# A change to a kernel

A Trainium2 kernel in Tile. Each change is traced through the code before it is run; then its result is given, and at the end why.

## The inputs

From the reference program:

~~~python
D_MODEL = 1024
BATCH = 1
SEQ = 512
DEPTH = 2
N_MIXERS = 2
N_SSD_LAYERS = (DEPTH + 1) // 2
N_HGRN_LAYERS = DEPTH // 2
SSD_EXPAND = 2
SSD_D_INNER = SSD_EXPAND * D_MODEL
SSD_HEAD_DIM = 64
SSD_N_HEADS = SSD_D_INNER // SSD_HEAD_DIM
SSD_N_GROUPS = 4
SSD_HEADS_PER_GROUP = SSD_N_HEADS // SSD_N_GROUPS
SSD_D_STATE = 128
SSD_CONV_WIDTH = 4
SSD_CHUNK = 128
SSD_BC_DIM = SSD_N_GROUPS * SSD_D_STATE
SSD_CONV_DIM = SSD_D_INNER + 2 * SSD_BC_DIM
SSD_IN_DIM = SSD_D_INNER + SSD_CONV_DIM + SSD_N_HEADS
HGRN_EXPAND = 128
HGRN_N_HEADS = D_MODEL // HGRN_EXPAND
HGRN_HEAD_V = D_MODEL // HGRN_N_HEADS
HGRN_CHUNK = 64
HGRN_IN_DIM = 4 * D_MODEL
D_FF = 4 * D_MODEL
PLE_DIM = 256
DEEPNORM_ALPHA = (2.0 * DEPTH) ** 0.25
DEEPNORM_BETA = (8.0 * DEPTH) ** -0.25
LN_EPS = 1e-5
RMS_EPS = 1e-5
kernel_name = "hybrid_ssd_hgrn2_deepnorm_trunk"
~~~

The reference program's inputs, by name, type and shape:

~~~text
x: float32 [1, 512, 1024]
p: float32 [2, 1, 512, 256]
ssd_w_in: float32 [1, 1024, 5152]
ssd_conv_w: float32 [1, 4, 3072]
ssd_conv_b: float32 [1, 3072]
ssd_dt_bias: float32 [1, 32]
ssd_a_log: float32 [1, 32]
ssd_d: float32 [1, 32]
ssd_norm_w: float32 [1, 2048]
ssd_w_out: float32 [1, 2048, 1024]
hgrn_w_in: float32 [1, 1024, 4096]
hgrn_lower_bounds: float32 [1, 1024]
hgrn_norm_w: float32 [1, 128]
hgrn_w_out: float32 [1, 1024, 1024]
ln_g: float32 [2, 2, 1024]
ln_b: float32 [2, 2, 1024]
mlp_w1: float32 [2, 1024, 4096]
mlp_w2: float32 [2, 4096, 1024]
ple_w_proj: float32 [2, 256, 1024]
ple_w_gate: float32 [2, 1024, 1024]
~~~

## The kernel

This version passes the check below. Parts that the changes do not touch are left out, as marked.

~~~python
from contextlib import ExitStack, nullcontext
import numpy as np
import concourse.bass as bass
from concourse import mybir
from concourse._compat import with_exitstack
F32 = mybir.dt.float32
F32R = mybir.dt.float32r
U8 = mybir.dt.uint8
AF = mybir.ActivationFunctionType
ALU = mybir.AluOpType
PSUM = bass.MemoryType.PSUM
P = 128
T = 512
NCH = 4
D = 1024
DI = 2048
NG = 4
FF = 4096
PLE = 256
ALPHA = 4.0 ** 0.25
EPS = 1e-5
LEAD = 100
RAWS = 3
FIRST = 1000
SOON = 40
EARLY = 60
PERIODS = ("TTTTTTTT",) + 3 * ("TTQTQTQTQTQTQTQ",) + ("QQQQQQQ",)
SUMS = (60, 300, 300, 300)
JOBS = "q2 q3 q4 q5 v2 q6 q7 v3 o".split()
FILL = (2.94, 1.15, 1.35, 1.95, 2.22)
VALUE_SUMS = 60
STEPS, PAIR4 = (2.0, 2.0, 1.4, 1.33), (2.65, 1.5, 1.25, 1.33)
AHEAD = 6.0
LAST = 0.78
CONSTS = dict(ident=P, triu=P, eps=1, convw=96, convb=24, dskip=16, snw=16, dtc=2, hlb=8, hnw=1)
@with_exitstack
def trunk(ctx: ExitStack, tc, a):
    nc = tc.nc
    pool = lambda name, bufs, **kw: ctx.enter_context(tc.tile_pool(name=name, bufs=bufs, **kw))
    cpool = pool("consts", 1)
    raws = pool("raws", RAWS)
    whip = pool("whip", 6)
    wlop = pool("wlop", 6)
    b8 = pool("b8", 9)
    accp = pool("accp", 1)
    w4 = pool("w4", 2)
    sm = pool("sm", 2)
    pad = pool("pad", 1)
    psj = pool("psj", 4, space=PSUM)
    pst = pool("pst", 1, space=PSUM)
    psy = pool("psy", 1, space=PSUM)
    psm = pool("psm", 1, space=PSUM)
    uid = [0]
    def nm(s):
        uid[0] += 1
        return f"{s}_{uid[0]}"
    def mk(p, shape, tag, dt=F32, **kw):
        return p.tile(list(shape), dt, tag=tag, name=nm(tag), **kw)
    def f32(t):
        return t.bitcast(F32)
    two = dict(xs=2, sz=2, cv=2, cm=2, cbm=2)
    mlp = dict(r=8, blk=2, sg=2)
    bufs = dict(ssd=dict(two, xs=4, sz=4, y=2, xdt=2, ecs=2, ss=2), mlp0=mlp, hgrn=dict(two, xs=4, sz=4, cv=4, y=2, pv=2, btok=2, sc=2, scb=2, qd=2), mlp1=mlp)
    phase = []
    def begin(name):
        if phase:
            phase[1].__exit__(None, None, None)
            phase.clear()
        phase.append(tc.tile_pool(name=name, bufs=1, reuse_waits="tile"))
        phase.append(phase[0].__enter__())
        phase.reverse()
        phase.append(bufs[name])
    def tmp(tag, shape, dt=F32):
        return mk(phase[0], shape, tag, dt, bufs=phase[2].get(tag, 1))
    def bank(p, tag):
        return mk(p, [P, T], tag)
    def bc(ap, axis, n):
        v = ap.unsqueeze(axis)
        shape = list(v.shape)
        shape[axis] = n
        return v.to_broadcast(shape)
    def unit(src, lead=LEAD, after=None):
        n = src.shape[1]
        with tc.high_priority(offset=lead):
            raw = mk(raws, [P, 1024], "raw")
            nc.sync.dma_start(raw[:, :n], src)
        return split(raw[:, :n], lead, after)
    def split(f, lead=LEAD, after=None):
        n = f.shape[1]
        with tc.high_priority(offset=lead):
            hi = mk(whip, [P, 1024], "whi", F32R)
            nc.scalar.copy(hi[:, :n], f)
            lo = mk(wlop, [P, 1024], "wlo", F32R)
            with behind(after):
                nc.vector.tensor_sub(lo[:, :n], f, f32(hi[:, :n]))
        return hi, lo
    def mm3(out, sh, sl, mh, ml, start, stop, **kw):
        nc.tensor.matmul(out, sh, mh, start=start, stop=False, **kw)
        nc.tensor.matmul(out, sh, ml, start=False, stop=False, **kw)
        return nc.tensor.matmul(out, sl, mh, start=False, stop=stop, **kw)
    class Split:
        def __init__(self, n):
            self.hi = [mk(b8, [P, 4, T], "b8", F32R) for _ in range((n + 3) // 4)]
            self.lo = [mk(b8, [P, 4, T], "b8", F32R) for _ in range((n + 3) // 4)]
        def h(self, k, sl=slice(0, T)):
            return self.hi[k // 4][:, k % 4, sl]
        def l(self, k, sl=slice(0, T)):
            return self.lo[k // 4][:, k % 4, sl]
    def project(src, xs, ps, m=P, tok=slice(0, T)):
        hi, lo = src
        for k in range(8):
            c = slice(k * m, (k + 1) * m)
            mm3(ps[:m, tok], hi[:, c], lo[:, c], xs.h(k, tok), xs.l(k, tok), k == 0, k == 7)
    nc.gpsimd.memset(mk(pad, [P, 16], "pad"), 0.0)
    begin("ssd")
    acc = mk(accp, [P, NCH, D], "acc")
    with tc.high_priority(offset=FIRST):
        zero = nc.const_aps.tensor(0.0, (P, 1), F32)
        ps = bank(psm, "pm")
        for _ in range(4):
            nc.tensor.matmul(ps[:, :256], zero.to_broadcast([P, P]), zero.to_broadcast([P, 256]), start=True, stop=True)
    x_s = Split(8)
    four = [(mk(whip, [P, 2, T], "whi", F32R), mk(wlop, [P, 2, T], "wlo", F32R)) for _ in range(4)]
    with tc.high_priority(offset=FIRST):
        slots = [acc[:, k, :].rearrange("p (a t) -> p a t", a=2) for k in range(4)]
        slots += [mk(w4, [P, 2, T], "ab"[k % 2]) for k in range(4)]
        for k in range(8):
            nc.sync.dma_start(slots[k], a["xw"][k])
            if k == 3:
                dtw = mk(raws, [P, 1024], "raw")
                nc.sync.dma_start(dtw[:, :256], a["wdt"])
        for k in range(8):
            hi, lo = (v[:, k % 2, :] for v in four[k // 2])
            (nc.scalar.copy if k else nc.vector.tensor_copy)(x_s.h(k), slots[k][:, 0, :])
            nc.vector.tensor_sub(x_s.l(k), slots[k][:, 0, :], f32(x_s.h(k)))
            for i in range(0, T, T if k else 256):
                cs = slice(i, i + (T if k else 256))
                nc.scalar.copy(hi[:, cs], slots[k][:, 1, cs])
                nc.vector.tensor_sub(lo[:, cs], slots[k][:, 1, cs], f32(hi[:, cs]))
    cst = mk(cpool, [P, sum(CONSTS.values())], "cst")
    nc.sync.dma_start(cst, a["cst"])
    cols, at = {}, 0
    for name, n in CONSTS.items():
        cols[name] = cst[:, at : at + n]
        at += n
    ident, triu, eps = cols["ident"], cols["triu"], cols["eps"]
    convw = cols["convw"].rearrange("p (i k) -> p i k", k=4)
    convb, dskip, snw, hlb, hnw = (cols[n] for n in ("convb", "dskip", "snw", "hlb", "hnw"))
    dtc = cols["dtc"]
    ones = tmp("cm", [P, P])
    nc.gpsimd.memset(ones, 1.0)
    one = mk(cpool, [P, 1], "one")
    nc.gpsimd.memset(one, 1.0)
    ones_s = mk(cpool, [P, 64], "ones_s")
    nc.gpsimd.memset(ones_s, 1.0 / 512)
    def ln_params(i):
        g = mk(w4, [P, D], "a")
        b = mk(w4, [P, D], "b")
        nc.sync.dma_start(g, a["ln"][2 * i : 2 * i + 1, :].to_broadcast([P, D]))
        nc.sync.dma_start(b, a["ln"][2 * i + 1 : 2 * i + 2, :].to_broadcast([P, D]))
        return g, b
    def layer_norm(i, c, gb, sums=None):
        src = acc[:, c, :]
        mv = mk(sm, [P, 2], "lnmv")
        sd = mk(sm, [P, 1], "lnsd")
        if sums is None:
            st = mk(sm, [P, 2, 6], "lnst")
            for h in range(2):
                nc.vector.bn_stats(st[:, h, :], src[:, h * 512 : (h + 1) * 512])
            nc.vector.bn_aggr(mv, st.rearrange("p a b -> p (a b)"))
            nc.scalar.activation(sd, mv[:, 1:2], AF.Sqrt, bias=eps)
        else:
            sq = mk(sm, [P, 2], "lnsq")
            nc.vector.tensor_scalar(mv[:, 0:1], sums[:, c, 0:1], sums[:, c, 1:2], -1.0 / D, ALU.add, ALU.mult)
            for h in range(2):
                nc.scalar.activation(
                    tmp("cbm" if i == 2 else "sg", [P, T]), src[:, h * 512 : (h + 1) * 512], AF.Square, bias=mv[:, 0:1], accum_out=sq[:, h : h + 1]
                )
            nc.vector.tensor_add(mv[:, 1:2], sq[:, 0:1], sq[:, 1:2])
            nc.scalar.activation(sd, mv[:, 1:2], AF.Sqrt, scale=1.0 / D, bias=eps)
        rs = mk(sm, [P, 1], "lnrs")
        nc.vector.reciprocal(rs, sd)
        shift = ALU.subtract if sums is None else ALU.add
        nc.vector.scalar_tensor_tensor(src, src, mv[:, 0:1], gb[0], shift, ALU.mult)
        nc.vector.scalar_tensor_tensor(src, src, rs, gb[1], ALU.mult, ALU.add)
    turned_last = []
    def behind(ins):
        return tc.issue_after(ins.ins) if ins is not None else nullcontext()
    def transpose_split(src, dst, c, apart, keep=None):
        sl = slice(c * P, (c + 1) * P)
        for q in range(2):
            pt = bank(psm, "pm") if (c == 3 if keep is not None else apart and q) else bank(pst, "pt")
            for j in range(4):
                k = 4 * q + j
                nc.tensor.transpose(pt[:, j * P : (j + 1) * P], src[:, k * P : (k + 1) * P], ident)
            v = pt.rearrange("p (j t) -> p j t", j=4)
            h = dst.hi[q][:, :, sl]
# ... lines 198 to 202 left out
            yield
    def out_part(units, n, xs, c, h, first, scale, last=False, sums=None):
        sl = slice(c * P, (c + 1) * P)
        ps = bank(psj, "pj")
# ... lines 207 to 211 left out
        with tc.high_priority(offset=SOON if last else 0):
# ... lines 213 to 218 left out
            else:
                nc.vector.tensor_add(d, ps, d)
    def out_project(w, xs, first, after=None, turned=None, sums=None, scale=None):
        if after is not None:
            units = [unit(w[i]) for i in range(4)]
# ... lines 224 to 234 left out
    def norm(i, keep=None):
        gb = ln_params(i)
        h_s = Split(8)
        sums = mk(sm, [P, NCH, 2], "lnsum") if i else None
        def chunk(c):
            with tc.high_priority(offset=LEAD if c == 3 and i % 2 == 0 else 0 if c > 1 and i == 1 else SOON):
                layer_norm(i, c, gb, sums)
        return h_s, chunk, lambda c: transpose_split(acc[:, c, :], h_s, c, c == 3 and i % 2 == 0, keep), sums
    def half_blocks(blk, z0, z1, p):
        ks = slice(2 * p, 2 * p + 2)
        a11, a12, a21, a22 = z0[:, :, 256:], z1[:, :, 256:], z0[:, :, :256], z1[:, :, :256]
        def put(name, f):
            hi, lo = blk[name][:, 0, ks, :], blk[name][:, 1, ks, :]
            nc.scalar.copy(hi, f)
            nc.vector.tensor_sub(lo, f, f32(hi))
# ... lines 250 to 259 left out
        put("s4", a12)
    def weight_sums(w, lead, after=None, queue=nc.gpsimd):
        t = [None] * 4
        for i in (2, 1, 3, 0):
            t[i] = [tmp("r", [P, 1024]) for _ in range(2)]
        def load(i, u, src):
            queue.dma_start(t[i][u], src)
        with tc.high_priority(offset=lead):
# ... lines 268 to 281 left out
    def block_product(w, blk, lead, first, after=None, turns=None, sums=None, low=None):
        t1, t2, t3, t4 = weight_sums(w, lead, after=low)
        seen = set() if first else {(i, j) for i in range(2) for j in range(2)}
        banks = {}
        def product(x, f, name, start, i, j, turns=None):
# ... lines 287 to 290 left out
            for c in range(2):
                ps = banks[name][c]
                sl = slice(c * P, (c + 1) * P)
                for k in range(4):
                    hi, lo = us[k // 2]
                    ks = slice((k % 2) * 512, (k % 2 + 1) * 512)
                    w_ = hi[:, ks], lo[:, ks]
                    mm3(ps, t[:, 0, k, sl], t[:, 1, k, sl], *w_, start and k == 0, k == 3, skip_group_check=True)
                    if turns and (c, k) in ((0, 3), (1, 1)):
                        next(turns)
                d = acc[:, 2 - 2 * i + c, j * 512 : (j + 1) * 512]
                with tc.high_priority(offset=SOON if after else 0):
                    if after and f in (w[1][0], t1, t4, w[1][1]):
                        nc.vector.tensor_tensor_reduce(
                            d, ps, d, 1.0, 0.0, ALU.add, ALU.add, sums[:, 2 - 2 * i + c, j : j + 1]
                        )
                    elif (i, j) in seen:
                        nc.vector.tensor_add(d, ps, d)
                    else:
                        nc.vector.scalar_tensor_tensor(d, d, ALPHA, ps, ALU.mult, ALU.add)
            seen.add((i, j))
        p1 = lambda: product("a11", w[0][0], "x", True, 0, 0)
        p2 = lambda: product("a12", w[1][0], "z", True, 0, 0)
        p6 = lambda: product("s2", t2, "x", False, 1, 0)
        p7 = lambda: product("s3", t3, "y", True, 1, 1)
        p5 = lambda: product("s1", t1, "x", False, 1, 1)
        p4 = lambda: product("a22", t4, "y", False, 1, 0)
        p3 = lambda: product("s4", w[1][1], "x", False, 0, 1, turns)
        for f in (p1, p7, p6, p4, p5, p2, p3) if after else (p1, p2, p6, p7, p5, p4, p3):
            f()
            if after and f is p5:
                after(0), after(1)
            if after and f is p3:
                after(2), after(3)
            yield
    def last_gate(wp, wg, h_s, p_s, kept, turned):
        t3, t1, t2, t4 = (tmp("r", [P, 1024]) for _ in range(4))
        with tc.high_priority(offset=SOON):
            nc.gpsimd.dma_start(t3, wg[4])
            nc.gpsimd.dma_start(t1, wg[4])
            nc.gpsimd.dma_start(t3, wg[5], accum_op=ALU.add)
            nc.gpsimd.dma_start(t1, wg[0], accum_op=ALU.add)
            nc.gpsimd.dma_start(t2, t3)
            nc.gpsimd.dma_start(t2, wg[0], accum_op=ALU.add)
            nc.gpsimd.dma_start(t4, t2)
            nc.gpsimd.dma_start(t4, wg[1], accum_op=ALU.add)
        pairs = [mk(b8, [P, 2, 4, 256], "b8", F32R) for _ in range(2)]
        cells = [mk(b8, [P, 4, T], "b8") for _ in range(3)] + [tmp("blk", [P, 4, T])]
        cell = lambda n: cells[n // 4][:, n % 4, :]
        tok = lambda c: slice(c * P, (c + 1) * P)
        def proj(ps, c, pu, cs=slice(0, T)):
            for k in range(2):
                ks = slice(k * 512 + cs.start, k * 512 + cs.stop)
                mm3(ps[:, cs], p_s[0][:, k, tok(c)], p_s[1][:, k, tok(c)], pu[0][:, ks], pu[1][:, ks], k == 0, k == 1)
        def negated(src):
            with tc.high_priority(offset=LEAD):
                raw = mk(raws, [P, 1024], "raw")
                nc.sync.dma_start(raw, src)
                hi = mk(whip, [P, 1024], "whi", F32R)
                nc.scalar.activation(hi, raw, AF.Copy, scale=-1.0)
                lo = mk(wlop, [P, 1024], "wlo", F32R)
                nc.vector.scalar_tensor_tensor(lo, raw, -1.0, f32(hi), ALU.mult, ALU.subtract)
            return hi, lo
        def direct(i, q):
            return lambda k, u: (h_s.h(2 * q + k, tok(2 * i + u)), h_s.l(2 * q + k, tok(2 * i + u)))
        def summed(n):
            t, ks = pairs[n // 2], 2 * (n % 2)
            return lambda k, u: (t[:, 0, ks + k, tok(u)], t[:, 1, ks + k, tok(u)])
        def part(ps, x, w, u, start, stop=True):
            for k in range(2):
                ks = slice(k * 512, (k + 1) * 512)
                mm3(ps, *x(k, u), w[0][:, ks], w[1][:, ks], start and k == 0, stop and k == 1, skip_group_check=True)
        def rest(ps, c, us, start):
            for k in range(4, 8):
                ks = slice((k % 2) * 512, (k % 2 + 1) * 512)
                hi, lo = us[k // 2 - 2]
                ins = mm3(ps, h_s.h(k, tok(c)), h_s.l(k, tok(c)), hi[:, ks], lo[:, ks], start and k == 4, k == 7, skip_group_check=True)
            return ins
        def final(c, h, g, pp, pin=None):
            sg = tmp("sg", [P, T])
            with behind(pin):
                nc.scalar.activation(sg, g, AF.Sigmoid, scale=-1.0 if h else 1.0)
            for ps, cs in pp:
                if callable(ps):
                    ps = ps()
                nc.vector.tensor_mul(sg[:, cs], ps[:, cs], sg[:, cs])
                fs = slice(h * 512 + cs.start, h * 512 + cs.stop)
                nc.vector.tensor_add(acc[:, c, fs], sg[:, cs], acc[:, c, fs])
                nc.sync.dma_start(a["out"][tok(c), fs], acc[:, c, fs])
        whole = slice(0, T)
        pu = unit(wp[0])
        b11 = unit(wg[0])
        turns = turned(1)
        b21 = unit(wg[1], SOON)
        us = [unit(wg[n], SOON) for n in (2, 3)]
        for c in range(NCH):
            ps = bank(psj, "pj")
            proj(ps, c, pu)
            nc.scalar.copy(cell(c), ps)
            if c in (1, 2):
                next(turns)
        x = [bank(psy, "py%d" % u) for u in range(2)]
        for u in range(2):
            part(x[u], direct(0, 0), b11, u, True)
            nc.scalar.copy(cell(4 + u), x[u])
        t3 = split(t3, SOON)
        turns = [turned(2), turned(3)]
        for u in range(2):
            z = bank(psj, "pj")
            next(turns[0])
            part(z, direct(0, 1), b21, u, True, False)
            next(turns[1])
            rest(z, u, us, False)
            nc.vector.tensor_add(cell(4 + u), z, cell(4 + u))
        a11, a12, a21, a22 = (kept[:, i, 2 * q : 2 * q + 2, :] for i in range(2) for q in range(2))
        def put(n, f):
            t, ks = pairs[n // 2], slice(2 * (n % 2), 2 * (n % 2) + 2)
            ins = nc.scalar.copy(t[:, 0, ks, :], f)
            nc.vector.tensor_sub(t[:, 1, ks, :], f, f32(t[:, 0, ks, :]))
            return ins
        with tc.high_priority(offset=LEAD):
            nc.vector.tensor_sub(a22, a22, a21)
            nc.vector.tensor_sub(a21, a11, a21)
            put(0, a21)
            nc.vector.scalar_tensor_tensor(a11, a22, -1.0, a11, ALU.mult, ALU.subtract)
            pin = put(1, a11)
            put(2, a22)
            nc.vector.scalar_tensor_tensor(a12, a12, -1.0, a11, ALU.mult, ALU.subtract)
            put(3, a12)
        raw = mk(raws, [P, 1024], "raw")
        pu = mk(w4, [P, 1024], "a", F32R), mk(w4, [P, 1024], "b", F32R)
        with tc.high_priority(offset=LEAD):
            nc.sync.dma_start(raw, wp[1])
            nc.scalar.copy(pu[0], raw)
# ... lines 425 to 431 left out
        t2, t4, t1 = split(t2), split(t4), split(t1)
# ... lines 433 to 458 left out
        ins = rest(x[1], 1, us, False)
        def piece(p, tag, cs):
            def make():
                ps = bank(p, tag)
                with behind(ins):
                    proj(ps, 1, pu, cs)
                return ps
            return make, cs
        final(1, 1, x[1], [piece(psj, "pj", slice(0, 256)), piece(psm, "pm", slice(256, 512))])
    def mlp_and_gate(layer, h_s, last):
# ... lines 469 to 517 left out
                next(tiles if op == "T" else products)
# ... lines 519 to 523 left out
        def turn(h, c):
            sl = slice(c * P, (c + 1) * P)
            pt = bank(pst, "pt")
            for j in range(4):
                nc.tensor.transpose(pt[:, j * P : (j + 1) * P], acc[:, c, h * 512 + j * P : h * 512 + (j + 1) * P], ident)
            v = pt.rearrange("p (j t) -> p j t", j=4)
            hh = x_n.hi[h][:, :, sl]
            nc.scalar.copy(hh, v)
            nc.scalar.copy(rows[c // 2][:, h, :, c % 2 * P : (c % 2 + 1) * P], v)
            nc.vector.tensor_sub(x_n.lo[h][:, :, sl], v, f32(hh))
        pps = {}
        def proj(c, pu):
            ps = pps[c] = bank(*((psj, "pj") if c > 1 and pps else (psy, "py%d" % (c % 2))))
            sl = slice(c * P, (c + 1) * P)
            for k in range(2):
                ks = slice(k * 512, (k + 1) * 512)
                mm3(ps, p_s[0][:, k, sl], p_s[1][:, k, sl], pu[0][:, ks], pu[1][:, ks], k == 0, k == 1)
# ... lines 541 to 568 left out
        return x_n, rows, late
    def values4(xs, rows, late):
        w = [[[a["whvg"][4 * j + 2 * i + u] for u in range(2)] for j in range(2)] for i in range(2)]
        t1, t2, t3, t4 = weight_sums(w, VALUE_SUMS)
        a11, a12, a21, a22 = (rows[i][:, j] for i in range(2) for j in range(2))
        res = [[mk(w4, [P, 2, T], "ab"[i]) for i in range(2)] for _ in range(2)]
        def put(f):
            t = mk(b8, [P, 2, 4, 256], "b8", F32R)
            nc.scalar.copy(t[:, 0], f)
            nc.vector.tensor_sub(t[:, 1], f, f32(t[:, 0]))
            return lambda k, c: tuple(t[:, i, k, c * P : (c + 1) * P] for i in range(2))
        def part(i, j):
            sl = lambda c: slice((2 * i + c) * P, (2 * i + c + 1) * P)
            return lambda k, c: (xs.h(4 * j + k, sl(c)), xs.l(4 * j + k, sl(c)))
        def product(x, us, banks, start, drain):
            for c in range(2):
                for k in range(4):
                    hi, lo = us[k // 2]
                    ks = slice(k % 2 * T, (k % 2 + 1) * T)
                    mm3(banks[c], *x(k, c), hi[:, ks], lo[:, ks], start and k == 0, k == 3, skip_group_check=True)
                with tc.high_priority(offset=SOON):
                    drain(c, banks[c])
        def first(i, j):
            return lambda c, ps: nc.scalar.copy(res[j][i][:, c], ps)
        def more(i, j):
            return lambda c, ps: nc.vector.tensor_add(res[j][i][:, c], ps, res[j][i][:, c])
# ... lines 595 to 597 left out
        with tc.high_priority(offset=EARLY):
# ... lines 599 to 620 left out
    ps = bank(psj, "pj")
# ... lines 622 to 672 left out
    def dt_tail():
        pt = bank(pst, "pt")
        for i, src in enumerate((dt, cs, wt)):
            nc.tensor.transpose(pt[:, i * P : (i + 1) * P], src, ident)
        t = mk(cpool, [P, 3, NCH, 32], "toks")
        nc.vector.tensor_copy(t, pt[:, : 3 * P].rearrange("p (i c h) -> p i c h", i=3, c=NCH))
        return t[:, 0], t[:, 2], t[:, 1]
    def conv_silu(ps, i, out):
        cv = tmp("cv", [P, T])
        nc.scalar.activation(cv, ps, AF.Identity, scale=convw[:, i, 3:4], bias=convb[:, i : i + 1])
        for k in range(3):
            d = 3 - k
            nc.vector.scalar_tensor_tensor(cv[:, d:], ps[:, : T - d], convw[:, i, k : k + 1], cv[:, d:], ALU.mult, ALU.add)
        nc.scalar.activation(out, cv, AF.Silu)
    wssd = a["wssd"]
    def projected(i):
        if i < 4:
            return first[i]
        ps = bank(psj, "pj")
        project(unit(wssd[i - 4]), x_s, ps)
        return ps
    def bc_group(g):
        bcm = []
        for which in range(2):
            ps = projected(10 * g + which)
            t = tmp(("bm", "cm")[which], [P, T])
            conv_silu(ps, 16 + 4 * which + g, t)
            bcm.append(t)
        return bcm
    def bc_prep(bcm, first):
        bm, cm = bcm
        pt = bank(psy, "py1") if first else bank(pst, "pt")
        for c in range(3):
            nc.tensor.transpose(pt[:, c * P : (c + 1) * P], bm[:, c * P : (c + 1) * P], ident)
        btok = tmp("btok", [P, 3, P])
        copied = nc.scalar.copy(btok, pt[:, : 3 * P].rearrange("p (c n) -> p c n", c=3))
        pc = bank(psy, "py0")
        for c in range(NCH):
            sl = slice(c * P, (c + 1) * P)
            nc.tensor.matmul(pc[:, sl], bm[:, sl], cm[:, sl], start=True, stop=True)
        cbm = tmp("cbm", [P, T])
        nc.vector.tensor_mul(
            cbm.rearrange("p (c l) -> p c l", c=NCH), pc.rearrange("p (c l) -> p c l", c=NCH), bc(triu, 1, NCH)
        )
        return copied, btok, cbm, cm
    toks = []
    def xz(j):
        ps = projected(10 * (j // 4) + 2 + 2 * (j % 4))
        xs = tmp("xs", [P, T])
        conv_silu(ps, j, xs)
        if j == 1:
            toks.extend(dt_tail())
        ps = projected(10 * (j // 4) + 3 + 2 * (j % 4))
        sz = tmp("sz", [P, T])
        nc.scalar.activation(sz, ps, AF.Silu)
        return xs, sz
    def core(j, xs, sz, y, toks, btok, cbm, cm, ss=None, other=None, decays=None):
        dt_tok, w_tok, cs_tok = toks
        csb = mk(w4, [P, 2, T], "a")
        nc.sync.dma_start(csb, bass.AP(tensor=csd.tensor, offset=csd.offset + 2 * j * T, ap=[[0, P], [T, 2], [1, T]]))
        pt = bank(pst, "pt")
        for c in range(NCH):
            nc.tensor.transpose(pt[:, c * P : (c + 1) * P], xs[:, c * P : (c + 1) * P], ident)
        xdt = tmp("xdt", [P, 8, 64])
        v = pt.rearrange("p (c h q) -> p (c h) q", c=NCH, h=2)
        xdt4 = xdt.rearrange("p (c h) q -> p c h q", c=NCH)
        hs = slice(2 * j, 2 * j + 2)
        ptv = pt.rearrange("p (c h q) -> p c h q", c=NCH, h=2)
        xw = tmp("xw", [P, 3, 2, 64])
        nc.vector.tensor_mul(xw, ptv[:, 0:3], bc(w_tok[:, 0:3, hs], 3, 64))
        nc.vector.tensor_mul(xdt4, ptv, bc(dt_tok[:, :, hs], 3, 64))
        pst_ = bank(psm, "pm")
        for c in range(3):
            nc.tensor.matmul(
                pst_[:, c * P : (c + 1) * P], btok[:, c, :], xw[:, c].rearrange("p h q -> p (h q)"), start=True, stop=True
            )
        cd = mk(sm, [P, 2, NCH], "cd")
        with behind(decays):
            nc.scalar.activation(cd, csb.rearrange("p h (c l) -> p h c l", c=NCH)[:, :, :, P - 1], AF.Exp)
        pv = tmp("pv", [P, 3, 2, 64])
        stv = pst_[:, : 3 * P].rearrange("p (c h q) -> p c h q", c=3, h=2)
        nc.vector.tensor_copy(pv[:, 0], stv[:, 0])
        for c in range(1, 3):
            nc.vector.tensor_mul(pv[:, c], pv[:, c - 1], bc(cd[:, :, c], 2, 64))
            nc.vector.tensor_add(pv[:, c], stv[:, c], pv[:, c])
        m = mk(w4, [P, 2, T], "b")
        for r in range(2):
# ... lines 760 to 764 left out
        nc.scalar.activation(m, m, AF.Exp)
        nc.vector.tensor_mul(m, m, bc(cbm, 1, 2))
        ecs = tmp("ecs", [P, 3 * P])
        for r in range(2):
            rs = slice(64 * r, 64 * r + 64)
            with behind(decays):
                nc.scalar.activation(ecs[rs], csb[rs, r, P:], AF.Exp)
        yds = []
        def diagonal():
            yds.append(bank(psy, "py%d" % (1 - j % 2)))
            for c in range(NCH):
                sl = slice(c * P, (c + 1) * P)
                for r in range(2):
                    mm = nc.tensor.matmul(
                        yds[0][64 * r : 64 * r + 64, sl], xdt[:, 2 * c + r, :], m[:, r, sl], start=True, stop=True
                    )
            return mm
        ri = None
        if other is not None:
            mm = diagonal()
            with behind(mm), tc.high_priority(offset=LEAD):
                for f in other:
                    f()
            with behind(mm):
                ri = None if ss is None else rms_group(ss)
        yo = bank(psm, "pm")
        carried = None
        for c in range(NCH - 1, 0, -1):
            with behind(carried):
                mm = nc.tensor.matmul(
                    yo[:, c * P : (c + 1) * P],
                    pv[:, c - 1].rearrange("p h q -> p (h q)"),
                    cm[:, c * P : (c + 1) * P],
                    start=True,
                    stop=True,
                )
            carried = carried or mm
        nc.vector.tensor_mul(ecs, yo[:, P:], ecs)
        def finish():
            nc.vector.scalar_tensor_tensor(y, xs, dskip[:, j : j + 1], yds[0], ALU.mult, ALU.add)
            nc.vector.tensor_add(y[:, P:], y[:, P:], ecs)
            nc.vector.tensor_mul(y, y, sz)
        return ri, diagonal, finish
    def sq_sum(y, ss):
        sq = tmp("ss" if ss is None else "sq", [P, T])
        nc.scalar.activation(sq, y, AF.Square)
        if ss is None:
            return sq
        nc.vector.tensor_add(ss, ss, sq)
        return ss
    def rms_group(ss):
        pr = bank(pst, "pt")
        for c in range(NCH):
            for r in range(0, P, 64):
                nc.tensor.matmul(
                    pr[r : r + 64, 64 * c : 64 * c + 64], ss[:, c * P + r : c * P + r + 64], ones_s, start=True, stop=True
                )
        ri = mk(sm, [P, NCH], "ri")
        nc.scalar.activation(ri, pr[:, : 64 * NCH].rearrange("p (c n) -> p c n", c=NCH)[:, :, 0], AF.Sqrt, bias=eps)
        nc.vector.reciprocal(ri, ri)
        return ri
    def ssd_out(g, s, ri, *after):
        out_project(a["wso"][4 * g : 4 * g + 4], s, False, *after, scale=ri)
# ... lines 828 to 833 left out
    for j in range(17):
        nbcm = bc_group(j // 4) if j % 4 == 0 and j < 16 else None
        cur = xz(j) if j < 16 else None
        if j == 4:
            nc.sync.dma_start(acc, a["x"])
            for c in range(NCH):
                nc.vector.tensor_scalar(acc[:, c, :], acc[:, c, :], ALPHA, None, ALU.mult)
        if pend is not None:
            i = j - 1
            if i % 4 == 0:
# ... lines 844 to 850 left out
            for _, n, done, y in half if i % 2 or i >= 14 else ():
                done()
                w = snw[:, n : n + 1]
                nc.scalar.activation(ys.h(n % 4), y, AF.Copy, scale=w)
                nc.vector.scalar_tensor_tensor(ys.l(n % 4), y, w, f32(ys.h(n % 4)), ALU.mult, ALU.subtract)
                ss = sq_sum(y, ss)
            if i % 2 or i >= 14:
                half = []
            if i % 4 == 3:
                outs.append((i // 4, ys, ss))
            if due:
                ssd_out(*outs.pop(0)[:2], ri)
        if nbcm is not None:
            bcm = nbcm
        pend = cur
    h_s, *after = norm(0)
    g, s, ss = outs.pop(0)
    ssd_out(g, s, rms_group(ss), *after)
    begin("mlp0")
    x_s, rows, late = mlp_and_gate(0, h_s, False)
    made = {}
    with tc.manual_schedule(engines={mybir.EngineType.PE}):
        values4(x_s, rows, late)
    begin("hgrn")
    lmask = mk(cpool, [P, 8, 32], "lmask", U8)
    lmf = mk(raws, [P, 1024], "raw")[:, :256].rearrange("p (m l) -> p m l", m=8)
    nc.sync.dma_start(lmf, a["lmask"])
    nc.vector.tensor_copy(lmask, lmf)
    scs = [tmp("sc", [P, NCH, P]) for _ in range(2)]
    scbs = [tmp("scb", [P, NCH, 32]) for _ in range(2)]
    for t in scs + scbs:
        nc.gpsimd.memset(t, 0.0)
    lb0 = mk(cpool, [P, 8], "lb0")
    nc.vector.tensor_sub(lb0, hlb, hlb)
    nc.scalar.activation(lb0, lb0, AF.Exp)
    lbr = mk(cpool, [P, 8], "lbr")
    nc.vector.reciprocal(lbr, lb0)
    nc.vector.tensor_mul(lb0, lb0, lbr)
    lb = mk(cpool, [P, 8], "lb")
    nc.vector.tensor_sub(lb, lb0, lb0)
    lbc = mk(cpool, [P, 8], "lbc")
    nc.vector.tensor_scalar(lbc, lb, -1.0, 1.0, ALU.mult, ALU.add)
    def vg(i):
        pss = {}
        units = []
        res = [mk(w4, [P, 2, T], "ab"[half]) for half in range(2)]
        for j, c in ((j, c) for j in range(4) for c in range(NCH)):
            if j == len(units):
                units.append(unit(a["whvg"][4 * i + j]))
            if j == 0:
                pss[c] = bank(psj, "pj")
            hi, lo = units[j]
            sl = slice(c * P, (c + 1) * P)
            for k in range(2):
                ks = slice(k * 512, (k + 1) * 512)
                x = x_s.h(2 * j + k, sl), x_s.l(2 * j + k, sl)
                mm3(pss[c], *x, hi[:, ks], lo[:, ks], j + k == 0, j == 3 and k == 1)
                yield 0.65
            if j == 3:
                nc.scalar.copy(res[c // 2][:, c % 2], pss[c])
        for r in res:
            nc.scalar.activation(r[:, :, 256:], r[:, :, 256:], AF.Silu)
        made["vg", i] = res
    def qf(h):
        ps = []
        for w in range(2):
            hi, lo = unit(a["whq"][2 * h + w])
            ps.append(bank(psj, "pj"))
            for k in range(8):
                c = slice(k * P, (k + 1) * P)
                mm3(ps[w], hi[:, c], lo[:, c], x_s.h(k), x_s.l(k), k == 0, k == 7)
                yield 0.65
            if w == 0:
                q = tmp("xs", [P, T])
                nc.scalar.copy(q, ps[0])
        f = tmp("sz", [P, T])
        nc.scalar.activation(f, ps[1], AF.Sigmoid)
        nc.scalar.activation(f, f, AF.Identity, scale=lbc[:, h : h + 1], bias=lb[:, h : h + 1])
        kk = tmp("cv", [P, T])
        nc.scalar.activation(kk, ps[1], AF.Sigmoid, scale=-1.0)
        nc.scalar.activation(kk, kk, AF.Copy, scale=lbc[:, h : h + 1])
# ... lines 932 to 946 left out
    def background():
        yield from qf(0)
        yield from qf(1)
        for job in JOBS:
            yield from {"v": vg, "q": qf}[job[0]](int(job[1])) if job != "o" else out0()
    bg = background()
    credit = [0.0]
    def need(*key):
        while key not in made:
            next(bg)
        return made[key]
    def fill(n):
        credit[0] += n
        while credit[0] > 0:
            n = next(bg, None)
            if n is None:
                return
            credit[0] -= n
    def blocks32(t):
        return t.rearrange("p (b u) -> p b u", u=32)
    def enter_heads(h0):
        R = range(2)
        q, f, kk = ([need("qf", h0 + r)[n] for r in R] for n in range(3))
        near = [tmp("qd", [P, T // 32, 88]) for r in R]
        qd = [t[:, :, 32:64] for t in near]
        for r in R:
            nc.vector.tensor_mul(qd[r], blocks32(q[r]), blocks32(f[r]))
            nc.scalar.copy(near[r][:, :, :32], blocks32(q[r]))
        made["core", h0] = q, f, kk, near, qd
    def hcore(h0, s, i0):
        R = range(2)
        if h0 == 0:
            enter_heads(0)
        q, f, kk, near, qd = made.pop(("core", h0))
        py = lambda r: bank(psy, "py%d" % r)
        tokens = lambda c, b: (slice(b, b + 32), slice(c * P + b, c * P + b + 32))
        def distant(r, u):
            sv = qd[r].rearrange("p k (s f u) -> p k s f u", f=4, u=u)
            tv = tot[r].rearrange("p (k s f) -> p k s f", k=T // 32, f=4)
            v2 = near[r][:, :, 64:80].rearrange("p k (s t u) -> p k s t u", t=2, u=u)
            v3 = near[r][:, :, 80:].rearrange("p k (s u) -> p k s u", u=u)
            for t in range(2):
                nc.vector.tensor_mul(v2[:, :, :, t], sv[:, :, :, 2 + t], bc(tv[:, :, :, 1 + t], 3, u))
            nc.vector.tensor_mul(v3, v2[:, :, :, 1], bc(tv[:, :, :, 1], 3, u))
# ... lines 991 to 997 left out
        for m in range(5):
# ... lines 999 to 1017 left out
            for r in R:
# ... lines 1019 to 1021 left out
                if m < 4:
# ... lines 1023 to 1026 left out
                    if m == 3:
                        nc.scalar.copy(new[:, :, :, 0], old[:, :, :, 0])
                        qd[r] = q[r]
                else:
                    qv = qd[r].rearrange("p (b two u) -> p b two u", two=2, u=half)
                    nc.vector.tensor_mul(qv[:, :, 1, :], qv[:, :, 1, :], bc(tv[:, :, 0], 2, half))
                nt.append(tots[r][:, toff : toff + nb])
                nc.vector.tensor_mul(nt[r], tv[:, :, 0], tv[:, :, 1])
            toff += nb
            tot = nt
            if m == 4:
                far = [t.rearrange("p k l -> p (k l)")[:, : 96 * NCH].rearrange("p (c d u) -> p c d u", c=NCH, u=32) for t in near]
                for r in R:
                    qv, tv = byblock(qd[r]), tot[r].rearrange("p (c b) -> p c b", c=NCH)
                    nc.vector.tensor_mul(far[r][:, :, :2], qv[:, :, 2:], bc(tv[:, :, 1:3], 3, 32))
                    nc.vector.tensor_mul(far[r][:, :, 2], far[r][:, :, 1], bc(tv[:, :, 1], 2, 32))
            for r in R:
                sc, scb, pc = scs[r], scbs[r], pcs[r]
                if m in wide:
                    n = 88 - wide[m]
                    u = half
                    pc = pc[:, : n * NCH].rearrange("p (c l) -> p c l", c=NCH)
                    if m == 0:
                        keep(scb, lmask[:, 0], pc[:, :, :32])
                    pc = pc[:, :, 32 - wide[m] :]
                    m0 = 1 + 3 * (m // 2)
                    keep(scb, lmask[:, m0], pc[:, :, :32])
                    sv = scb.rearrange("p c (s f u) -> p c s f u", f=4, u=u)
                    mv = lmask.rearrange("p m (s f u) -> p m s f u", f=4, u=u)
                    v2 = pc[:, :, 32:48].rearrange("p c (s t u) -> p c s t u", t=2, u=u)
                    for t in range(2):
                        keep(sv[:, :, :, 2 + t], mv[:, m0 + 1, :, 2 + t], v2[:, :, :, t])
                    keep(sv[:, :, :, 3], mv[:, m0 + 2, :, 3], pc[:, :, 48:].rearrange("p c (s u) -> p c s u", u=u))
                elif m == 4:
                    pc = pc[:, 224:288].rearrange("p (c l) -> p c l", c=NCH)
                    keep(scb[:, :, 16:], lmask[:, 7, 16:], pc)
                    for b in range(0, P, 32):
                        bs = slice(b, b + 32)
                        nc.scalar.copy(sc[bs, :, bs], scb[bs])
            if m not in wide:
                yield FILL[0] * pace[m // 2]
        row = lambda k, odd: 32 * (3 - k if odd else k)
        first = lambda k: 288 + 128 * (k == 2)
        runs = [[(0, 0), (0, 2)], [(1, 0), (1, 2), (2, 1), (2, 3)], [(2, 0), (2, 2), (1, 1), (1, 3)], [(0, 1), (0, 3)]]
        runs = [[(k, c, b) for k, c in run for b in range(k + 1, 4)] for run in runs]
        for r in R:
            qv = byblock(qd[r])
            for group in zip(*runs):
                for k, c, b in group:
                    g, at, s0 = row(k, c % 2), first(k) + 32 * ((3 - k) * (c // 2) + b - k - 1), c * P + 32 * k
                    qs = qv[:, c, b] if b == k + 1 else far[r][:, c, 2 if k == 0 and b == 3 else b - 2]
                    nc.tensor.matmul(pcs[r][g : g + 32, at : at + 32], kk[r][:, s0 : s0 + 32], qs, start=True, stop=True)
        nt = []
        for r in R:
            kv, tv = byblock(kk[r]), tot[r].rearrange("p (c b) -> p c b", c=NCH)
            wv = tots[r][:, toff : toff + 2 * NCH].rearrange("p (c b) -> p c b", c=NCH)
            nt.append(tots[r][:, toff + 2 * NCH : toff + 3 * NCH])
            nc.vector.tensor_mul(wv[:, :, 1], tv[:, :, 2], tv[:, :, 3])
            nc.vector.tensor_mul(wv[:, :, 0], tv[:, :, 1], wv[:, :, 1])
            nc.vector.tensor_mul(kv[:, :, :2], kv[:, :, :2], bc(wv, 3, 32))
            nc.vector.tensor_mul(kv[:, :, 2], kv[:, :, 2], bc(tv[:, :, 3], 2, 32))
            nc.vector.tensor_mul(nt[r], tv[:, :, 0], wv[:, :, 0])
        heads = [t.rearrange("p (c b) -> p c b", c=NCH)[:, :, 0] for t in tot]
        tot = nt
        def settle(r):
            qv = byblock(qd[r])
            nc.vector.tensor_mul(qv[:, :, 1], qv[:, :, 1], bc(heads[r], 2, 32))
            nc.vector.tensor_mul(qv[:, :, 2:], far[r][:, :, 0::2], bc(bc(heads[r], 2, 2), 3, 32))
            for k in range(3):
                for odd in range(2):
                    g, n = row(k, odd), 96 - 32 * k
                    pc = pcs[r][g : g + 32, first(k) : first(k) + 2 * n].rearrange("p (c l) -> p c l", c=2)
                    nc.scalar.copy(scs[r][32 * k : 32 * k + 32, odd::2, 32 * (k + 1) :], pc)
        yield FILL[0] * pace[3]
        kt = []
        for r in R:
            pt = bank(psm, "pm") if r else bank(pst, "pt")
            for c in range(3):
                nc.tensor.transpose(pt[:, c * P : (c + 1) * P], kk[r][:, c * P : (c + 1) * P], ident)
            kt.append(tmp("btok", [P, 3, P]))
            nc.scalar.copy(kt[r], pt[:, : 3 * P].rearrange("p (c k) -> p c k", c=3))
            settle(1 - r)
            yield FILL[1]
        res = need("vg", h0 // 2)
        v = lambda c, r: res[c // 2][:, c % 2, r * P : (r + 1) * P]
        sg = lambda c, r: res[c // 2][:, c % 2, 256 + r * P : 256 + (r + 1) * P]
        sv = []
        for r in R:
            pss = py(1) if r else bank(pst, "pt")
            for c in range(3):
                nc.tensor.matmul(pss[:, c * P : (c + 1) * P], kt[r][:, c, :], v(c, r), start=True, stop=True)
            sv.append(tmp("pv", [P, 3, P]))
            carried = nc.scalar.copy(sv[r][:, 0], pss[:, 0:P])
            for c in range(1, 3):
                nc.vector.scalar_tensor_tensor(
                    sv[r][:, c], sv[r][:, c - 1], tot[r][:, c : c + 1], pss[:, c * P : (c + 1) * P], ALU.mult, ALU.add
                )
            yield FILL[2]
        if h0 < 6:
            for r in R:
                need("qf", h0 + 2 + r)
            with tc.issue_after(carried.ins):
                enter_heads(h0 + 2)
        os = []
        for r in R:
            po = py(r)
            for c in range(NCH):
                sl = slice(c * P, (c + 1) * P)
                nc.tensor.matmul(po[:, sl], scs[r][:, c, :], v(c, r), start=True, stop=c == 0)
                if c:
                    nc.tensor.matmul(po[:, sl], qd[r][:, sl], sv[r][:, c - 1, :], start=False, stop=True)
            ms = mk(sm, [P, NCH], "hms")
            o = tmp("cbm", [P, NCH, P])
            for c in range(NCH):
                nc.scalar.activation(o[:, c, :], po[:, c * P : (c + 1) * P], AF.Square, accum_out=ms[:, c : c + 1])
            nc.scalar.activation(ms, ms, AF.Sqrt, scale=1.0 / P, bias=eps)
            ri = mk(sm, [P, NCH], "hri")
            nc.vector.reciprocal(ri, ms)
            for c in range(NCH):
                nc.vector.scalar_tensor_tensor(
                    o[:, c, :], po[:, c * P : (c + 1) * P], ri[:, c : c + 1], sg(c, r), ALU.mult, ALU.mult
                )
            os.append(o)
            yield FILL[3]
        for r in R:
            pt = bank(psm, "pm") if r else bank(pst, "pt")
            for c in range(NCH):
                nc.tensor.transpose(pt[:, c * P : (c + 1) * P], os[r][:, c, :], ident)
            nc.scalar.activation(s.h(i0 + r), pt, AF.Copy, scale=hnw[:, 0:1])
            nc.vector.scalar_tensor_tensor(s.l(i0 + r), pt, hnw[:, 0:1], f32(s.h(i0 + r)), ALU.mult, ALU.subtract)
            yield FILL[4]
    halves = []
    with tc.manual_schedule(engines={mybir.EngineType.PE}):
        for h in range(0, 8, 2):
            if h % 4 == 0:
                halves.append(Split(4))
            if h == 0:
                need("qf", 1)
                fill(AHEAD)
            scale = 1.0 if h < 6 else LAST
            for n in hcore(h, halves[-1], h % 4):
                fill(n * scale)
        for _ in bg:
            pass
    h_s, *after = norm(2)
    out_project(a["who"][4:8], halves[1], False, *after)
    begin("mlp1")
    mlp_and_gate(1, h_s, True)
    phase[1].__exit__(None, None, None)
def _levels():
    i = np.arange(P)
    out = np.zeros((P, 8, 32), np.float32)
    s, l = i[:, None] % 32, i[None, :32]
    out[:, 0, :] = s == l
    for n, u in ((1, 1), (4, 4)):
        for d in range(3):
            out[:, n + d, :] = (s // u == l // u - d - 1) & (s // (4 * u) == l // (4 * u))
    out[:, 7, :] = (s < 16) & (l >= 16)
    return out
def _tiles_m(w):
    k, m = w.shape
    return np.ascontiguousarray(w.reshape(k // P, P, m // P, P).transpose(2, 1, 0, 3)).reshape(m // P, P, k)
def _tiles_g(w):
    k = w.shape[0]
    v = w.reshape(k // 512, 2, 2, P, 2, 512).transpose(0, 4, 1, 3, 2, 5)
    return np.ascontiguousarray(v).reshape(k // 128, P, D)
def _tiles_h(w):
    k = w.shape[0]
    v = w.reshape(k // 256, 2, P, 2, 512).transpose(3, 0, 2, 1, 4)
    return np.ascontiguousarray(v).reshape(k // 128, P, D)
def _tiles_vg(wv, wg):
    v = np.stack([wv, wg]).reshape(2, 4, 2, P, 4, 256).transpose(4, 1, 3, 2, 0, 5)
    return np.ascontiguousarray(v).reshape(16, P, 1024)
def _cols(v):
    return np.ascontiguousarray(v.reshape(-1, P).T)
def _rows(v):
    return np.ascontiguousarray(v.reshape(-1, P, v.shape[1]).transpose(1, 0, 2))
def kernel(**inputs):
# ... lines 1205 to 1223 left out
    dtc = np.tile(np.stack([g["ssd_dt_bias"][0], g["ssd_a_log"][0]], axis=1), (4, 1))
# ... lines 1225 to 1258 left out
    for name, v in arrays.items():
        v = np.ascontiguousarray(v)
        feeds[f"in_{name}"] = v
        args[name] = nc.dram_tensor(f"in_{name}", v.shape, mybir.dt.from_np(v.dtype), kind="ExternalInput").ap()
    args["csd"] = nc.dram_tensor("csd", (32, T), F32).ap()
    args["out"] = nc.dram_tensor("out_0", (T, D), F32, kind="ExternalOutput").ap()
# ... lines 1265 to 1269 left out
~~~

## The check

Each version is built for the chip and then run in the instruction-level simulator with its race detector on. The run must end, and the outputs must be finite and agree with the reference within bounds. A version can fail by a data race, a semaphore race, a deadlock, NaN or inf, wrong values, a read of memory that it has not written, or a refusal by the build. The simulator fills memory that was never written with NaN and refuses most reads of bytes that still belong to an earlier tile. Tile gives a tile its slot at its first write; tiles of one tag take their slots in the order in which the code first writes them, while other ready work may be reordered; a deadlock over slots is found when the kernel is built. The race detector takes semaphore waits and drains, with what follows from them, as order. Queue order serves between TensorE's matmuls and transposes, except in the row-tile case below; on another engine it does not order a compute instruction's write after an earlier compute instruction's read, whatever the distance. It also counts as data races, when nothing orders them, two engines on one PSUM bank and 32-partition quadrant, reads included; two matmuls from different row tiles of one tiling mode into one bank and quadrant; and two Pool instructions in which different Q7 cores both read or both write the same 16 partitions, the cores being counted from each operand's start partition. A wait on an engine's compute instruction covers its earlier compute instructions. Most reads of SBUF or PSUM bytes last written under another tensor's name are refused, padding included.

## Change 1, to the kernel above

~~~diff
--- before.py
+++ after.py
@@ -60,7 +60,7 @@
         return t.bitcast(F32)
     two = dict(xs=2, sz=2, cv=2, cm=2, cbm=2)
     mlp = dict(r=8, blk=2, sg=2)
-    bufs = dict(ssd=dict(two, xs=4, sz=4, y=2, xdt=2, ecs=2, ss=2), mlp0=mlp, hgrn=dict(two, xs=4, sz=4, cv=4, y=2, pv=2, btok=2, sc=2, scb=2, qd=2), mlp1=mlp)
+    bufs = dict(ssd=dict(two, xs=1, sz=4, y=2, xdt=2, ecs=2, ss=2), mlp0=mlp, hgrn=dict(two, xs=4, sz=4, cv=4, y=2, pv=2, btok=2, sc=2, scb=2, qd=2), mlp1=mlp)
     phase = []
     def begin(name):
         if phase:
@@ -147,6 +147,8 @@
     convw = cols["convw"].rearrange("p (i k) -> p i k", k=4)
     convb, dskip, snw, hlb, hnw = (cols[n] for n in ("convb", "dskip", "snw", "hlb", "hnw"))
     dtc = cols["dtc"]
+    identr = tmp("identr", [P, P], F32R)
+    nc.vector.tensor_copy(identr, ident)
     ones = tmp("cm", [P, P])
     nc.gpsimd.memset(ones, 1.0)
     one = mk(cpool, [P, 1], "one")
@@ -716,10 +718,17 @@
         )
         return copied, btok, cbm, cm
     toks = []
+    made_by = {}
+    keepalive = []
     def xz(j):
         ps = projected(10 * (j // 4) + 2 + 2 * (j % 4))
-        xs = tmp("xs", [P, T])
-        conv_silu(ps, j, xs)
+        xs0 = mk(phase[0], [P, T + 8], "xsa%d" % (j % 4), F32, bufs=1)
+        conv_silu(ps, j, xs0[:, :T])
+        xs = mk(phase[0], [P, T + 8], "xsa%d" % (j % 4), F32R, bufs=1)
+        mset = nc.gpsimd.memset(f32(xs)[:, T:], 0.0)
+        xs = xs[:, :T]
+        made_by[id(xs)] = mset
+        keepalive.append(xs)
         if j == 1:
             toks.extend(dt_tail())
         ps = projected(10 * (j // 4) + 3 + 2 * (j % 4))
@@ -732,7 +741,8 @@
         nc.sync.dma_start(csb, bass.AP(tensor=csd.tensor, offset=csd.offset + 2 * j * T, ap=[[0, P], [T, 2], [1, T]]))
         pt = bank(pst, "pt")
         for c in range(NCH):
-            nc.tensor.transpose(pt[:, c * P : (c + 1) * P], xs[:, c * P : (c + 1) * P], ident)
+            tr = nc.tensor.transpose(pt[:, c * P : (c + 1) * P].bitcast(F32R), xs[:, c * P : (c + 1) * P], identr)
+            tc.add_manual_dep(tr.ins, made_by[id(xs)].ins.name, mybir.DependencyInfo(mybir.DependencyClass.Sync, mybir.DependencyReason.DATA))
         xdt = tmp("xdt", [P, 8, 64])
         v = pt.rearrange("p (c h q) -> p (c h) q", c=NCH, h=2)
         xdt4 = xdt.rearrange("p (c h) q -> p c h q", c=NCH)
@@ -801,7 +811,7 @@
             carried = carried or mm
         nc.vector.tensor_mul(ecs, yo[:, P:], ecs)
         def finish():
-            nc.vector.scalar_tensor_tensor(y, xs, dskip[:, j : j + 1], yds[0], ALU.mult, ALU.add)
+            nc.vector.scalar_tensor_tensor(y, f32(xs), dskip[:, j : j + 1], yds[0], ALU.mult, ALU.add)
             nc.vector.tensor_add(y[:, P:], y[:, P:], ecs)
             nc.vector.tensor_mul(y, y, sz)
         return ri, diagonal, finish
~~~

### Trace

1. The diff, hunk by hunk.
 - Hunk 1: `bufs["ssd"]["xs"]` goes from 4 to 1. It touches tag "xs" of pool "ssd".
 - Hunk 2: a new tile `identr` [128,128] F32R in the ssd pool, filled by a VectorE copy from `ident`.
 - Hunk 3: `xz` makes two tiles of shape [128,520] under one tag `"xsa%d" % (j % 4)` with bufs=1. `xs0` (F32) receives `conv_silu`. `xs` (F32R) receives a Pool memset on columns 512..519. `xs[:, :T]` is returned, and `made_by` records the memset.
 - Hunk 4: the four transposes in `core` write `pt` (pool pst, tag "pt") viewed as F32R, read `xs` and `identr`, and get a Sync dependency on the memset.
 - Hunk 5: `finish` reads `f32(xs)` in place of `xs`.

2. Tag "xs" at one buffer. Does anything in the ssd phase still take it? The call `tmp("xs", [P, T])` in `xz` is removed. The other printed use, `q = tmp("xs", [P, T])` in `qf`, runs after `begin("hgrn")`, whose entry keeps `xs=4`. Lines 622 to 672 and 828 to 850 are partly left out; in the printed lines the new value governs nothing.

3. Space. Before: "xs" held 4 × 512 × 4 = 8192 bytes a partition. After, in the printed lines: four tags × one slot × 520 × 4 = 8320 bytes, plus `identr` at 128 × 4 = 512 bytes, so 8832. The printed growth is 640 bytes before padding. The total cannot be formed because lines of the ssd phase, such as 622 to 672, are partly left out, so the sum is skipped.

4. `identr`. Who writes it before the first read? `nc.vector.tensor_copy(identr, ident)` writes all 128 × 128 elements, after `nc.sync.dma_start(cst, a["cst"])`, which Tile orders by the read of `cst`. The tag has one tile and one slot. Both operands are in SBUF from partition 0, with one input, which suits VectorE; the line `nc.vector.tensor_sub(lo[:, :n], f, f32(hi[:, :n]))` shows an F32R destination from that engine, and the element size is 4 bytes on both sides. Its neighbours on VectorE are the start-up splits, which share no bytes with it. The first read, in `core(0)`, finds it written.

5. The memset. `nc.gpsimd.memset(f32(xs)[:, T:], 0.0)` writes columns 512..519, bytes 2048..2079 of each of 128 partitions, in SBUF, which GpSimd may write. Its Pool neighbours `memset(ones, 1.0)`, `memset(one, 1.0)`, `memset(ones_s, ...)` and the other xsa memsets all start at partition 0, so core k handles partitions 16k..16k+15 in each. Different cores never meet on one group of 16 partitions.

6. Slots of "xsa", by hand. Can two tiles in one slot lock up?
 - j=0: `xs0` takes slot xsa0 at `nc.scalar.activation(out, cv, AF.Silu)`. No instruction reads `xs0`; the name appears only in the `conv_silu` call. It is released once the Silu completes. The memset is the first write of `xs`, which then takes the same slot.
 - j=1,2,3: the same on xsa1, xsa2, xsa3.
 - j=4: the new `xs0` wants xsa0, held by `xs` of j=0. Its readers are the transposes of `core(0)`, traced in trip j=1 (i=0), and `finish` of head pair 0, run by `done()` when `i % 2` holds, i=1, trip j=2. Both precede trip 4 and need nothing from it.
 - j=7: xsa3 is held by `xs` of j=3, finished at i=3, trip j=4.
 - j=6: xsa2 is held by `xs` of j=2, finished at i=3, trip j=4.
 - j=15: xsa3 is held by `xs` of j=11, finished at i=11, trip j=12. At j=16 `cur` is None.
 The Silu write order on ScalarE changes nothing against four rotating slots. The Pool queue gains a wait per trip on the Silu of that trip, and the printed ssd loop has no Pool instruction that the Silu depends on. No cycle forms in the printed lines; how `half` is filled is left out.

7. The manual dependency. `made_by[id(xs)]` is keyed on the sliced object, which `xz` returns and which travels through `cur` and `pend`. `keepalive` stops the id from being reused. The call to `core` lies in lines 844 to 850, which are left out. With that object passed on, the key is found. The edge runs transpose to memset, in the argument order `tc.add_manual_dep(from_inst, to_inst.name, ...)`, and the memset is traced earlier. As a wait of the transpose on the memset it extends the chain Silu → release of `xs0` → memset → transpose. The Silu's write is therefore ordered before the transposes' reads, and a race on these bytes is closed by that chain.

8. Legality of the transposes. All three operands are 4-byte types. The Trainium skill, "PSUM — Partial Sum Buffer", states that transposes write the input dtype uncast and that a PSUM write needs a 4-byte dtype; F32R in, F32R out meets both. Each output is 128 columns, 512 bytes, c=0..3 filling bytes 0..2047 of one bank. Whether a float32r transpose has further operand rules, such as on the producer of its input, the Trainium skill does not say; a refusal stays possible and is not shown.

9. Who writes `xs[:, 0:512]` under the name of `xs`? `mk` names every tile through `nm(tag)`, which bumps `uid`, so `xs0` and `xs` are distinct tensors, xsa0_n and a later xsa0_m. The writes to the slot for j=0:
 - columns 0..511: the Silu, under `xs0`;
 - columns 512..519: the memset, under `xs`.
 The first transpose of `core(0)` reads `xs[:, 0:128]`, bytes 0..511 of each partition. These were last written under `xs0`. The memset claims the slot but leaves those bytes untouched, and hunk 4 adds an ordering only, no write. The check refuses most reads of bytes last written under another tensor's name. Were the two tiles placed at different addresses, the bytes would never have been written at all. It occurs for `xs` of j=0 on every schedule.

10. `finish`. `scalar_tensor_tensor(y, f32(xs), dskip[...], yds[0], ...)` has one SBUF tensor input, one PSUM input and a 4-byte view, all legal. It reads columns 0..511 of `xs` again, with the fault of step 9, but later than the transposes, since `yds[0]` descends from `pt` through `xdt`.

11. Weighing. Slots, Pool neighbours and ordering close in steps 5 to 7. A build refusal would come first if one exists: the F32R transpose, or space, neither of which a printed line or a rule demonstrates. The certain fault is step 9's: a read of columns 0..511 of `xs` meets bytes that belong to the earlier tile `xs0`. The forecast is that the build goes through and the simulator refuses that read.

Verdict before the run: it reads memory that it has not written, or goes out of bounds (chance of passing: 5 in 100).

### Result

The version read memory that it had not written, or went out of bounds.

~~~text
RuntimeError: Attempt to read data for sbuf tensor xsa0_47_358 (id: 46) accessed memory that's potentially conflicting with
  - xsa0_45_351 (line 58, id: 44)
~~~

## Trying a fix

Step 9 found this fault. The refused read is of `xsa0_47_358` (id 46), the F32R `xs` of j=0; the conflicting `xsa0_45_351` (id 44) is its `xs0`, number 46 going to `cv`. The Silu must write columns 0..511 under the name that `core` and `finish` read.

~~~diff
--- before.py
+++ after.py
@@ -723,7 +723,6 @@
     def xz(j):
         ps = projected(10 * (j // 4) + 2 + 2 * (j % 4))
-        xs0 = mk(phase[0], [P, T + 8], "xsa%d" % (j % 4), F32, bufs=1)
-        conv_silu(ps, j, xs0[:, :T])
         xs = mk(phase[0], [P, T + 8], "xsa%d" % (j % 4), F32R, bufs=1)
+        conv_silu(ps, j, xs[:, :T])
         mset = nc.gpsimd.memset(f32(xs)[:, T:], 0.0)
         xs = xs[:, :T]
~~~

The Silu and the memset now fill all 520 columns of one tile, and every read names that tile. Four slots in rotation hold what `xs=4` held, with no space added. The new risk is accuracy: the Silu now writes F32R, which rounds as the `hi` halves are rounded, and no low half is kept. That rounded value feeds both the scan and the skip term, so wrong values are the main danger. Chance of passing: 60 in 100.

The patched version passed the check.

The run confirms that the build accepts a Silu written as F32R and that the rounded `xs` stays within the bounds; the patched version was not run on a chip. The patch cures the fault: one tile owns the columns written and read. It gives up the unrounded `xs` in both the scan and `finish`. The memset and `add_manual_dep` stay, though no printed line reads the padding. The call that passes this tile to `core` is in left-out lines, but the build found the key in `made_by[id(xs)]`, so `core` receives that slice.

## Why change 1 failed

The rule is the check's: most reads of bytes last written under another tensor's name are refused. The padding memset gives the second tile the slot but not columns 0..511, and `add_manual_dep` orders the read without writing anything. In the passing kernel `conv_silu(ps, j, xs)` wrote the very tile that was read. On a chip both tiles share one address and the memset follows the Silu, so the right bytes would likely be read and only the checker objects (not run).

The trace in hindsight. Step 9 decided it, and its case of one shared slot is the one that occurred. The counts of step 3 hold for the printed lines: 8192, 8320 + 512 = 8832, growth 640. Steps 6 and 7 rested on the left-out lines that fill `half` and call `core`. The results settle those doubts and those of steps 3 and 8 as far as the build goes: no slot cycle was found, the F32R transpose was accepted and there was space. One clause of step 6 is false: the printed loop does have a Pool instruction that the Silu depends on, because from trip 4 on the first write into a slot waits, through the release of the earlier `xs`, for the memset of four trips before; that wait closes no cycle. The second read, in step 10, keeps its line in the patched version and is mended by the same edit, since the Silu now writes the tile that `f32(xs)` views. With `xs0` gone, the chain of step 7 through its release is gone too; the Silu and the transposes now meet on one tile, which Tile orders directly.

To carry over. When a change retypes data by opening a second tile of another dtype on the same tag and slot, check that the columns read are written under the new tile's name; a memset of padding and a manual dependency order the read but write none of those bytes. Let the producer write the new tile, where its rounding is within the bounds, or give the new tile a slot of its own and copy the data into it.
